# A change to a kernel

A Trainium2 kernel in raw Bass. Each change is traced through the code before it is run; then its result is given, and at the end why.

## The inputs

From the reference program:

~~~python
D_MODEL = 1024
BATCH = 1
SEQ = 512
DEPTH = 2
GRID_W = 64
CTX_LEN = 256
ROPE_BASE = 10000.0
ALPHA = (2 * DEPTH) ** 0.25
BETA = (8 * DEPTH) ** -0.25
N_EVEN = (DEPTH + 1) // 2
N_ODD = DEPTH // 2
Q_BLOCK = 128
EPS = 1e-5
NEG = -1e30
H_MLA = 8
MLA_NOPE = 64
MLA_ROPE = 32
MLA_V = 64
MLA_Q_LORA = 384
MLA_KV_LORA = 256
H_RET = 4
RET_DK = 128
RET_DV = 128
RET_CHUNK = 128
AB_IN = MLA_Q_LORA + MLA_KV_LORA + MLA_ROPE + 2 * H_RET * RET_DK + 2 * H_RET * RET_DV
AB_MIX = H_MLA * MLA_V + H_RET * RET_DV
H_M = 8
M_DK = 64
M_DV = 128
M_CHUNK = 64
CONV_W = 3
M_IN = 2 * H_M * M_DK + 2 * H_M * M_DV + 4 * H_M
M_MIX = H_M * M_DV
D_FF = -(-8 * D_MODEL // (3 * 256)) * 256
kernel_name = 'hybrid_mla_retention_mlstm_dit'
_drawn_inputs = setup_inputs
def setup_inputs(seed: int = 0) -> dict:
    key = jax.random.key(seed)
    ks = jax.random.split(key, 24)
    f32 = jnp.float32
    D = D_MODEL
    def nrm(k, shape, s):
        return s * jax.random.normal(k, shape, f32)
    ret_base = jnp.log1p(-(2.0 ** (-5.0 - jnp.arange(H_RET, dtype=f32))))
    f_lin = jnp.linspace(3.0, 6.0, H_M, dtype=f32)
    zeros_h = jnp.zeros((H_M,), f32)
    gate_base = jnp.stack([zeros_h, f_lin, zeros_h, f_lin])
    return {
        'x': nrm(ks[0], (BATCH, SEQ, D), 1.0),
        'c': nrm(ks[1], (BATCH, D), 1.0),
        'ctx': nrm(ks[2], (BATCH, CTX_LEN, D), 1.0),
        'c_ctx': nrm(ks[3], (D,), 1.0),
        'mod_w': nrm(ks[4], (DEPTH, D, 6 * D), 0.5 * D ** -0.5),
        'mod_b': nrm(ks[5], (DEPTH, 6 * D), 0.02),
        'ln_g': 1.0 + nrm(ks[6], (DEPTH, 2, D), 0.02),
        'ln_b': nrm(ks[7], (DEPTH, 2, D), 0.02),
        'ffn_w_in': nrm(ks[8], (DEPTH, D, 2 * D_FF), D ** -0.5),
        'ffn_w_out': nrm(ks[9], (DEPTH, D_FF, D), BETA * D_FF ** -0.5),
        'ab_w_in': nrm(ks[10], (N_EVEN, D, AB_IN), D ** -0.5),
        'mla_q_norm': 1.0 + nrm(ks[11], (N_EVEN, MLA_Q_LORA), 0.02),
        'mla_w_uq': nrm(ks[12], (N_EVEN, MLA_Q_LORA, H_MLA * (MLA_NOPE + MLA_ROPE)), MLA_Q_LORA ** -0.5),
        'mla_kv_norm': 1.0 + nrm(ks[13], (N_EVEN, MLA_KV_LORA), 0.02),
        'mla_w_ukv': nrm(ks[14], (N_EVEN, MLA_KV_LORA, H_MLA * (MLA_NOPE + MLA_V)), MLA_KV_LORA ** -0.5),
        'ret_log_decay': ret_base * (1.0 + nrm(ks[15], (N_EVEN, 2, H_RET), 0.05)),
        'ab_w_out': nrm(ks[16], (N_EVEN, AB_MIX, D), BETA * AB_MIX ** -0.5),
        'm_w_in': nrm(ks[17], (N_ODD, D, M_IN), D ** -0.5),
        'm_conv_w': nrm(ks[18], (N_ODD, CONV_W, 2 * H_M * M_DK), CONV_W ** -0.5),
        'm_conv_b': nrm(ks[19], (N_ODD, 2 * H_M * M_DK), 0.02),
        'm_gate_b': gate_base[None] + nrm(ks[20], (N_ODD, 4, H_M), 0.1),
        'm_norm_g': 1.0 + nrm(ks[21], (N_ODD, M_MIX), 0.02),
        'm_w_out': nrm(ks[22], (N_ODD, M_MIX, D), BETA * M_MIX ** -0.5),
    }
def setup_inputs(seed=0):
    import zlib
    import numpy as np
    out = dict(_drawn_inputs(seed))
    spreads = {}
    factors = {'ctx': 3.534,
     'c_ctx': 2.898,
     'mod_b': 4.931,
     'mla_q_norm': 8.0,
     'mla_w_uq': 8.0,
     'mla_kv_norm': 8.0,
     'mla_w_ukv': 3.29,
     'ret_log_decay': 3.245,
     'm_conv_b': 8.0,
     'm_norm_g': 8.0}
    for name, (base, spread) in spreads.items():
        noise = np.random.default_rng([zlib.crc32(name.encode()), seed]).standard_normal(out[name].shape)
        drawn = base * np.exp(spread * noise) if base else spread * noise
        out[name] = __import__('jax').numpy.asarray(drawn.astype(out[name].dtype))
    for name, factor in factors.items():
        out[name] = (out[name] * factor).astype(out[name].dtype)
    return out
~~~

## The kernel

This version passes the check below. Parts that the changes do not touch are left out, as marked.

~~~python
from contextlib import ExitStack
import numpy as np
import concourse.bass as bass
from concourse import mybir
F32 = mybir.dt.float32
F32R = mybir.dt.float32r
ALU = mybir.AluOpType
ACT = mybir.ActivationFunctionType
AX = mybir.AxisListType
P = 128
D = 1024
KD = D // P
# ... lines 13 to 87 left out
def build(nc, x, c, ctx, c_ctx, mod_w, mod_b, ln_g, ln_b, ffn_w_in, ffn_w_out, ab_w_in, mla_q_norm, mla_w_uq,
# ... lines 89 to 109 left out
    modc = sb("modc", [P, DEPTH, 6, KD, 2])
# ... lines 111 to 189 left out
    fcol = sb("fcol", [P, 2, LT, H_M], at=m1)
    negm = lnbuf[:, :, :].rearrange("p a t -> p (a t)")[:, 0:2 * LAT].rearrange("p (d t) -> p d t", d=2)
    ph = phase()
    wlo1 = sb("wlo1", [P, 2, UNIT], F32R, at=ph)
    gb = sb("gb", [P, 1], at=ph)
    qr = under(("qr", [P, 2, LAT], F32))
    cpad = sb("cpad", [P, 2, T + 4], at=ph)
    cacc = sb("cacc", [P, 2, T + 2], at=ph)
    li = sb("li", [P, 2, T], at=ph)
    lf = sb("lf", [P, 2, T], at=ph)
    gt = sb("gt", [P, 2, T], at=ph)
    gbc = sb("gbc", [P, 2, T], at=ph)
    wr = lf
    qx = sb("qx", [P, 2, LAT], F32R, at=ph)
    ph.close()
    ph = phase()
    _, wsp_out1 = under(("wsp_out1_pad", [P, 816], F32), ("wsp_out1", [P, 2, 2, UNIT], F32R))
    pe_ = sb("pe", [P, 2, 2, 2, LAT], at=ph)
    kw = sb("kw", [P, 2, 2, TT, P], at=ph)
    stt_ = sb("states", [P, 2, 2, LT, M_DV + 1], at=ph)
    hbt = sb("hbt", [P, 2, 2, 2, M_DV], at=ph)
    dab = sb("dab", [P, 2, 2, 2], at=ph)
    dcol = sb("dcol", [P, 2, 2, LT], at=ph)
    mst = sb("mst", [P, LT * H_M, 6], at=ph)
    mmv = sb("mmv", [P, LT * H_M, 2], at=ph)
    mrs = sb("mrs", [P, LT * H_M], at=ph)
    ph.close()
    m1.close()
    ph = phase()
    hhi = sb("hhi", [P, KD, T], F32R, at=ph)
    hlo_raw = under(("hlo_raw", [P, KD, T], F32))
    hlo = sb("hlo", [P, KD, T], F32R, at=ph)
    ZW = T + 4
    uhi, ulo = under(("uhi", [P, 8, T], F32R), ("ulo", [P, 8, T], F32R))
    zhi, zlo = sb("zhi", [P, KD, ZW], F32R, at=ph), sb("zlo", [P, KD, ZW], F32R, at=ph)
    wsplit = sb("wsplit", [P, RING, 2, UNIT], F32R, at=ph)
    sg = sb("sg", [P, 2, T], at=ph)
    hu = sb("hu", [P, 2, T], at=ph)
    late_c = sb("late_c", [P, 2, 2, 4], at=ph)
    ph.close()
    def w_part(s, part):
        return wsplit[:, (s + 2) % RING, part, :]
    def hidden(third, j):
        return (u0[:, 0, :], u0[:, 1, :]) if third == 0 and j == 0 else (uhi[:, j, :], ulo[:, j, :])
    ph = phase()
    orow = sb("orow", [P, LT, D], at=ph)
    ph.close()
    PS = [es.enter_context(nc.psum_tensor(f"ps{i}", [P, 1024], F32)) for i in range(4)]
    def half(i):
# ... lines 239 to 246 stand in the diff
    freed_by = []
    u = v = 0
    for stage, count in STAGES:
        NB[stage], UB[stage], SB[stage] = len(freed_by), u, v
        for _ in range(count):
            if stage.startswith("mod"):
                freed_by.append((True, u))
            else:
                freed_by.append((False, v))
                v += 1
            if not stage.startswith("ffn"):
                u += 1
    MOD_AT = {}
    for stage, _ in STAGES:
        if stage.startswith("mod"):
            MOD_AT[int(stage[3]), int(stage[4])] = len(MOD_AT) + 1
    FB = (SB["ffn0"], SB["ffn1"])
    FT = (0, N_FFN)
    JB = (0, FC)
    ZB = (0, KD + 3 * KD)
    NT = (T, LAT)
    SEGS = (((0, LAT, 0), (LAT, T, 1)), ((0, LAT, 0),))
    ALL_SEGS = SEGS[0]
# ... lines 270 to 276 stand in the diff
    def view(slot, k):
        return ring[:, slot, :].rearrange("p (k n) -> p k n", k=k)
    landed = [sem(f"landed{i}") for i in range(RING)]
    consts_in, tabs_in, x_in, wq_in, wkv_in, gate_in = (sem(s) for s in ("consts_in", "tabs_in", "x_in", "wq_in", "wkv_in", "gate_in"))
    unit_done = sem("unit_done")
    vec_T, vec_ev, scol_ok, xT_mm, xT_ev = (sem(s) for s in ("vec_T", "vec_ev", "scol_ok", "xT_mm", "xT_ev"))
    mod_row, mod_T = sem("mod_row"), sem("mod_T")
    mod_ev = sem("mod_ev")
    input_full, input_hi, input_lo, xa_done, gains_ok = (sem(s) for s in ("input_full", "input_hi", "input_lo", "xa_done", "gains_ok"))
    ln_sub, ln_subp = sem("ln_sub"), sem("ln_subp")
    ip_ev, sq_made, rms_mm, rms_ln, rms_ready, cq_norm = (sem(s) for s in ("ip_ev", "sq_made", "rms_mm", "rms_ln", "rms_ready", "cq_norm"))
    rope_mm, rope_ev, rope_done, rg_ready = (sem(s) for s in ("rope_mm", "rope_ev", "rope_done", "rg_ready"))
    strip_in, strip_exp = sem("strip_in"), sem("strip_exp")
    ret_s, ret_p, ret_o, ret_ev, ret_var, ret_rstd = (sem(s) for s in ("ret_s", "ret_p", "ret_o", "ret_ev", "ret_var", "ret_rstd"))
    mp_mm, mp_ev, mrope_mm, mrope_ev, mrope_done, qr_cp, kr_cp = (sem(s) for s in ("mp_mm", "mp_ev", "mrope_mm", "mrope_ev", "mrope_done", "qr_cp", "kr_cp"))
    att_s, att_nmx, att_exp, att_t, att_tA, att_tB, att_o, att_n = (sem(s) for s in ("att_s", "att_nmx", "att_exp", "att_t", "att_tA", "att_tB", "att_o", "att_n"))
    oT_mm, oT_hi, oT_ev, z_ev = sem("oT_mm"), sem("oT_hi"), sem("oT_ev"), sem("z_ev")
    ln_sq, ln_sum1, ln_sum2, ln_mm, ln_mean, ln_var, ln_rstd, ln_norm, x_new = (sem(s) for s in ("ln_sq", "ln_sum1", "ln_sum2", "ln_mm", "ln_mean", "ln_var", "ln_rstd", "ln_norm", "x_new"))
    z_hi, z_lo, z_cols, late_gate = (sem(s) for s in ("z_hi", "z_lo", "z_cols", "late_gate"))
    hi_made, lo_made, ffn_tile, silu_done, h_done, uhi_done, ulo_done = (sem(s) for s in ("hi_made", "lo_made", "ffn_tile", "silu_done", "h_done", "uhi_done", "ulo_done"))
    gate_w, gate_mm, gate_ev, f_ev, conv_done, silu_ev, vg_ev, pad_ok = (sem(s) for s in ("gate_w", "gate_mm", "gate_ev", "f_ev", "conv_done", "silu_ev", "vg_ev", "pad_ok"))
    ls_in, ls_ln, rows_ok, floor_in, floor_ok, tr_mm, tr_ev = (sem(s) for s in ("ls_in", "ls_ln", "rows_ok", "floor_in", "floor_ok", "tr_mm", "tr_ev"))
    row_zero, nx_hi, nx_lo, wr_in, wr_exp, qr_in, qx_hi, qx_lo, sel_ok = (sem(s) for s in ("row_zero", "nx_hi", "nx_lo", "wr_in", "wr_exp", "qr_in", "qx_hi", "qx_lo", "sel_ok"))
    m_kt, m_kw, m_mb, mexp, msel, m_qb, m_q, m_s, m_p, m_u, m_st = (sem(s) for s in ("m_kt", "m_kw", "m_mb", "mexp", "msel", "m_qb", "m_q", "m_s", "m_p", "m_u", "m_st"))
    m_o, m_num, mvar, mrstd, mn_done = (sem(s) for s in ("m_o", "m_num", "mvar", "mrstd", "mn_done"))
    eps_ok, ones_ok = sem("eps_ok"), sem("ones_ok")
    out_mm, out_st = sem("out_mm"), sem("out_st")
    out_ev = [sem("out_ev_even"), sem("out_ev_odd")]
    dve_step, act_step, pool_step = sem("dve_step"), sem("act_step"), sem("pool_step")
    F_COLS = [0, P, 2 * P, 3 * P, 4 * P, C_KR] + [C_RQ + P * i for i in range(4)] + [C_RK + P * i for i in range(4)]
    NF = len(F_COLS)
    RET_TILES = [(j, 0) for j in range(TT)] + [(j, 1) for j in range(LT, TT)]
    def ret_off(j, seg):
        return j * LAT if seg == 0 else TT * LAT + (j - LT) * CTX
    NP = H_M // 2
    def sel_head(h):
        return selx[0:NROW, h // 2, LAT + P * (h % 2):LAT + P * (h % 2 + 1)]
    def sel_pair(p):
        return selx[0:NROW, H_M // 2 + p // 2, LAT + P * (p % 2):LAT + P * (p % 2 + 1)]
    def order_tile(d, n):
        return n if d == 0 else LT - 1 - n
    def out_bank(i):
        return PS[2 + i % 2]
    M_SCALE, R_SCALE, A_SCALE = M_DK ** -0.5, RET_D ** -0.5, DQ ** -0.5
    N_ATT = H_MLA * TT
    MLA = [("q_rope", g) for g in range(H_MLA // QG)] + [(kind, i) for kind in ("q_nope", "k_nope") for i in range(H_MLA // 2)] \
        + [("values", i) for i in range(TT // 2)]
    M_MOD = 5
    def mla_pair(m):
        return PS[(0, 2, 1)[m % 3]]
# ... lines 327 to 337 left out
    def _(sp):
# ... lines 339 to 344 left out
        def mod_units(l, g):
            for k in range(KD):
                n = NB[f"mod{l}{g}"] + k
                slot_free(n)
                unit(n, ring[:, n % RING, :], mod_w[l, k * P:(k + 1) * P, g * D:(g + 1) * D])
        for g in range(2):
            mod_units(0, g)
# ... lines 352 to 373 left out
        mod_units(0, 3)
# ... lines 375 to 377 left out
            for c0, a, b in ((KV_NOPE, 0, NOPE), (KV_V, NOPE, NOPE + MLA_V)):
                dst = wukv[:, k, c0:c0 + H_MLA * (b - a)].rearrange("p (h d) -> p h d", h=H_MLA)
                sp.dma_start(dst, w_kv[k, :, :, a:b]).then_inc(wkv_in, 16)
        mod_units(0, 4)
        mod_units(0, 2)
        for l, g in ATT_MODS:
            mod_units(l, g)
        w_out = ab_w_out[0].rearrange("(k p) n -> p k n", p=P)
        for m in range(KD):
            n = NB["out0"] + m
            slot_free(n)
            unit(n, view(n % RING, KD), w_out[:, :, m * P:(m + 1) * P])
        def ffn_units(l):
            first = NB[f"ffn{l}"]
            w_up = ffn_w_in[l].rearrange("(k p) n -> p k n", p=P)
            w_dn = ffn_w_out[l].rearrange("(k p) n -> p k n", p=P)
            U = FB[l]
            for third, (j0, nj) in enumerate(THIRDS):
                start = 0
                if third == 0:
                    for s in range(4):
                        slot_free(first + s)
                        c0 = (j0 + s // 2) * P + (s % 2) * D_FF
                        n = (first + s) % RING
                        unit(n, view(n, KD), w_up[:, :, c0:c0 + P])
                    start = 1
                with sp.Fori(start, nj // 2) as it:
                    for s in range(4):
                        sp.wait_ge(lo_made, it * 4 + (U + s - RING + 1))
                        n = (first + s) % RING
                        unit(n, view(n, KD), w_up[:, :, bass.ds(it * (2 * P) + ((j0 + s // 2) * P + (s % 2) * D_FF), P)])
                U += 2 * nj
                with sp.Fori(0, 2) as it:
                    for s in range(4):
                        sp.wait_ge(lo_made, it * 4 + (U + s - RING + 1))
                        n = (first + s) % RING
                        dst = ring[:, n, 0:nj * P].rearrange("p (k n) -> p k n", k=nj)
                        unit(n, dst, w_dn[:, j0:j0 + nj, bass.ds(it * (4 * P) + s * P, P)])
                U += KD
        ffn_units(0)
        mod_units(1, 2)
        mod_units(1, 3)
        w_in = m_w_in[0].rearrange("(k p) n -> p k n", p=P)
        for i in range(N_IN1):
            n = NB["in1"] + i
            slot_free(n)
            if i < 8:
                unit(n, view(n % RING, KD), w_in[:, :, i * P:(i + 1) * P])
            elif i >= 16:
                unit(n, ring[:, n % RING, :], w_in[:, i - 16, C_MO:C_MO + H_M * M_DV])
# ... lines 428 to 434 stand in the diff
            slot_free(n)
            unit(n, view(n % RING, KD), w_out[:, :, m * P:(m + 1) * P])
        ffn_units(1)
        for t in range(LT):
            sp.wait_ge(out_ev[t % 2], t // 2 + 1)
            sp.dma_start(out[0, t * P:(t + 1) * P, :], orow[:, t, :]).then_inc(out_st, 16)
        sp.wait_ge(out_st, 16 * LT)
    @block.tensor
    def _(pe):
        pe.sem_inc(ffn_tile, TILE_CREDIT)
        def loaded(n):
            pe.wait_ge(landed[n % RING], 16 * (n // RING + 1))
        pe.wait_ge(consts_in, 16 * 13)
        pe.transpose(half(0)[:, 0:96], brow[0:96, :], ident[0:96, 0:96])
        pe.transpose(half(1)[:, 0:V_ROWS], vrow[0:V_ROWS, :], ident[0:V_ROWS, 0:V_ROWS]).then_inc(vec_T, 1)
        s_kv = scol[:, :].rearrange("p (v k) -> p k v", v=2)
        def mod_rows(l, g, pair, first=0, end=KD):
            for k in range(first, end):
                n = NB[f"mod{l}{g}"] + k
                loaded(n)
                for b in range(4):
                    mm = pe.matmul(pair[32 * b:32 * b + 2, 256 * b:256 * (b + 1)], s_kv[:, k, :], ring[:, n % RING, 256 * b:256 * (b + 1)],
                                   start=(k == 0), stop=(k == KD - 1))
                mm.then_inc(unit_done, 1)
        def mod_rows_stacked(l, g, bank, first=0, end=KD):
            for k in range(first, end):
                n = NB[f"mod{l}{g}"] + k
                loaded(n)
                for b in range(4):
                    mm = pe.matmul(bank[32 * b:32 * b + 2, 0:256], s_kv[:, k, :], ring[:, n % RING, 256 * b:256 * (b + 1)],
                                   start=(k == 0), stop=(k == KD - 1))
                mm.then_inc(unit_done, 1)
        def mod_columns(l, g, pair):
            pe.wait_ge(mod_row, MOD_AT[l, g])
            for b in range(KD):
                mm = pe.transpose(pair[:, 2 * b:2 * b + 2], mrow[0:2, b * P:(b + 1) * P], ident[0:2, 0:2])
            mm.then_inc(mod_T, 1)
        pe.wait_ge(scol_ok, 1)
        mod_rows(0, 0, PS[3], 0, 2)
        pe.wait_ge(x_in, 16 * 2)
        for k in range(KD):
            b = 1 + k % 2
            if k >= 2:
                pe.wait_ge(xT_ev, k - 1)
            for t in range(TT):
                mm = pe.transpose(PS[b][:, t * P:(t + 1) * P], xin[:, t, k * P:(k + 1) * P], ident)
            mm.then_inc(xT_mm, 1)
            if k + 2 < KD:
                mod_rows(0, 0, PS[3], k + 2, k + 3)
            else:
# ... lines 485 to 487 left out
        mod_columns(0, 0, PS[3])
        mod_rows(0, 1, PS[0], 5, KD)
        mod_columns(0, 1, PS[0])
# ... lines 491 to 525 left out
        for f in range(NF):
# ... lines 527 to 536 left out
            if f == 3:
                pe.wait_ge(mod_ev, MOD_AT[0, 0])
# ... lines 539 to 585 left out
        def ret_values(h):
# ... lines 587 to 589 left out
            else:
                pe.wait_ge(rg_ready, 3)
                pe.wait_ge(mod_ev, MOD_AT[0, 3])
# ... lines 593 to 604 left out
        mod_columns(0, 3, PS[2])
# ... lines 606 to 616 left out
        for m, (kind, i) in enumerate(MLA):
            pair = mla_pair(m)
            if m == 1:
                mod_columns(0, 4, PS[1])
            if m == 2:
                pe.wait_ge(mod_ev, MOD_AT[0, 4])
# ... lines 623 to 650 left out
            if m == len(MLA) - 1:
                mod_columns(0, 2, PS[3])
        def att_scores(it):
            h, t = divmod(it, TT)
            if it >= 2:
                pe.wait_ge(att_exp, it - 1)
            else:
                pe.wait_ge(mp_ev, len(MLA))
            if t == 0:
                pe.wait_ge(qr_cp, h + 1)
                pe.wait_ge(kr_cp, h + 1)
            for a, b, _ in (ALL_SEGS if t < LT else ALL_SEGS[1:]):
                mm = pe.matmul(PS[it % 2][:, a:b], qh[0:DQ, h, t * P:(t + 1) * P], kh[0:DQ, h, a:b], start=True, stop=True)
            mm.then_inc(att_s, 1)
        def att_transpose(it):
            t = it % TT
            pe.wait_ge(att_exp, it + 1)
            if it >= 1:
                pe.wait_ge(att_tA, lat_items(it - 1))
                pe.wait_ge(att_tB, it)
            for j in range(0 if t < LT else LT, TT):
                mm = pe.transpose(PS[2][:, j * P:(j + 1) * P], pa[:, it % 2, j * P:(j + 1) * P], ident)
            mm.then_inc(att_t, 1)
        def att_values(it):
            h, t = divmod(it, TT)
            pe.wait_ge(att_tA, lat_items(it))
            pe.wait_ge(att_tB, it + 1)
            if it >= 1:
                pe.wait_ge(att_n, it)
            else:
                pe.wait_ge(mod_ev, MOD_AT[0, 2])
            j0 = 0 if t < LT else LT
            for j in range(j0, TT):
                mm = pe.matmul(half(6)[:, 0:MLA_V], paT[:, it % 2, j * P:(j + 1) * P],
                               va[:, j, h * MLA_V:(h + 1) * MLA_V], start=(j == j0), stop=(j == TT - 1))
            mm.then_inc(att_o, 1)
        for i in range(N_ATT + 2):
            if i < N_ATT:
                att_scores(i)
            if i >= 2:
                att_values(i - 2)
            if 1 <= i <= N_ATT:
                att_transpose(i - 1)
            q, k = divmod(i - ATT_MOD_FIRST, ATT_MOD_STEP)
            if 0 <= q < len(ATT_MODS):
                if k == 0:
                    pe.wait_ge(mod_ev, MOD_AT[ATT_MODS[q - 1] if q else (0, 2)])
                if k < KD:
                    mod_rows_stacked(*ATT_MODS[q], half(7), k, k + 1)
                if k == ATT_MOD_STEP - 1:
                    mod_columns(*ATT_MODS[q], half(7))
        def out_projection(l, source, h_hi, h_lo, wsp):
            for c in range(KD):
                if c >= 4:
# ... lines 705 to 716 stand in the diff
            for m in range(KD):
                if m < 4:
                    pe.wait_ge(oT_ev, KD * l + 5 + m)
                else:
                    pe.wait_ge(z_ev, ZB[l] + m - 3)
                split_unit(f"out{l}", m)
                for k in range(KD):
                    if m == 0:
                        pe.wait_ge(oT_ev, KD * l + k + 1)
                    w_hi, w_lo = (wsp[:, a, m % 2, k * P:(k + 1) * P] for a in range(2))
                    mm = project(op_pair(m), w_hi, w_lo, h_hi[:, k, :], h_lo[:, k, :], k == 0, k == KD - 1, SEGS[l])
                mm.then_inc(unit_done, 1)
        def ln_with_mod(i, z, first, second=None):
            pe.wait_ge(z_ev, z - 1)
            mod_rows(*first, PS[2], 0, 3)
            ln_sums(i)
            mod_rows(*first, PS[2], 3, KD)
            if second:
                pe.wait_ge(z_ev, z)
                mod_rows(*second, PS[3], 0, 3)
            mod_columns(*first, PS[2])
            if second:
                mod_rows(*second, PS[3], 3, KD)
                mod_columns(*second, PS[3])
            pe.wait_ge(mod_ev, MOD_AT[second or first])
        def ln_sums(i):
            l = i // 2
            for q, (src, ready, count) in enumerate(((s1, ln_sum1, i + 1), (s2, ln_sum2, KD * (i + 1)))):
                pe.wait_ge(ready, count)
                for a, b, _ in SEGS[l]:
                    mm = pe.matmul(ln_pairs(i)[q][:, a:b], ones, src[:, a:b], start=True, stop=True)
                mm.then_inc(ln_mm, 1)
        def ffn(l):
            U, J = FB[l], JB[l]
            z0 = ZB[l] + KD
            for third, (j0, nj) in enumerate(THIRDS):
                def tile(s, k, hi, lo, last):
                    return project(PS[s], w_part(s, 0)[:, k * P:(k + 1) * P], w_part(s, 1)[:, k * P:(k + 1) * P], hi, lo, k == 0, last, SEGS[l])
                def late_tile(s, k):
                    ws = slice(k * P, (k + 1) * P)
                    for w, z, st, sp_ in ((0, zhi, k == 0, False), (0, zlo, False, False), (1, zhi, False, k == KD - 1)):
                        for a, b, at in LATE_MM[l]:
                            mm = pe.matmul(PS[s][:, at:at + b - a], w_part(s, w)[:, ws], z[:, k, a:b], start=st, stop=sp_)
                    return mm
                if third == 0:
                    pe.wait_ge(z_cols, l + 1)
                    for s in range(4):
                        pe.wait_ge(lo_made, U + s + 1)
                        if s == 2:
                            pe.wait_ge(ln_mean, 2 * l + 1)
# ... lines 767 to 917 left out
                    js = (LT, LT + 1) if n == 0 else (order_tile(d, n - 1),)
                    bank, at = (half(2 + d), (M_DV + 1) * n) if n < LT - 1 else (half(0), (M_DV + 1) * d)
                    for j in js:
                        for b in range(2):
                            rows = slice(M_DK * b, M_DK * (b + 1))
                            mm = pe.matmul(bank[rows, at:at + M_DV + 1], kw[:, p % 2, d, j, rows], mv[:, j, 2 * p + b, :],
                                           start=(j == js[0]), stop=(j == js[-1]))
            mm.then_inc(m_u, 1)
        def m_values(i):
            p, c = divmod(i, LT)
            if i < 2:
                pe.wait_ge(vg_ev, 8)
            else:
                pe.wait_ge(m_num, i - 1)
            if c == 0:
                pe.wait_ge(m_st, p + 1)
            cols = slice(c * P, (c + 1) * P)
            def dst(b, d):
                at = 512 * b + (M_DV + 1) * d
                return out_bank(i)[:, at:at + M_DV + 1]
            for d in range(2):
                n = order_tile(d, c)
                for b in range(2):
                    rows = slice(M_DK * b, M_DK * (b + 1))
                    pe.matmul(dst(b, d), qs[rows, p % 2, d, cols], stt_[rows, p % 2, d, n, :], start=(d == 0), stop=False,
                              skip_group_check=True)
            for d in range(2):
                for b in range(2):
                    mm = pe.matmul(dst(b, d), pe_[:, p % 2, b, d, cols], mv[:, c, 2 * p + b, :], start=False, stop=True,
                                   skip_group_check=True)
            mm.then_inc(m_o, 1)
        key_rows(0)
        max_rows(0, 0)
        query_rows(0)
        max_rows(0, 1)
        m_scores(0)
        m_updates(0)
        for p in range(1, NP + 1):
            i = LT * (p - 1)
            if p < NP:
                key_rows(p)
                max_rows(p, 0)
            m_values(i)
            if p < NP:
                query_rows(p)
                max_rows(p, 1)
            m_values(i + 1)
            if p < NP:
                m_scores(p)
            m_values(i + 2)
# ... lines 968 to 974 stand in the diff
        pe.wait_ge(ln_rstd, 4)
        for k in range(KD):
            pe.wait_ge(x_new, k + 1)
            for t in range(LT):
                mm = pe.transpose(PS[t][:, k * P:(k + 1) * P], xT[:, k, t * P:(t + 1) * P], ident)
                if k == KD - 1:
                    mm.then_inc(out_mm, 1)
    @block.scalar
    def _(act):
        steps = 0
        def step(ins):
            nonlocal steps
            steps += 1
            ins.then_inc(act_step, 1)
            act.wait_ge(act_step, steps)
        rows = [(c[0], V_C, 8), (c_ctx, V_CC, 8), (ln_g.rearrange("l s n -> (l s n)"), V_LG, 32),
                (ln_b.rearrange("l s n -> (l s n)"), V_LB, 32), (mla_q_norm[0], V_QN, KQ), (mla_kv_norm[0], V_KVN, KKV),
                (m_conv_w[0].rearrange("w n -> (w n)"), V_CW, 24), (m_conv_b[0], V_CB, 8), (m_norm_g[0], V_NG, 8)]
        act.dma_start(kc[:, :], consts[:, 0:K_BASE]).then_inc(consts_in, 16)
        for src, at, nr in rows:
            act.dma_start(vrow[at:at + nr, :], src.rearrange("(r n) -> r n", n=P)).then_inc(consts_in, 16)
        for l in range(DEPTH):
            act.dma_start(brow[48 * l:48 * l + 48, :], mod_b[l].rearrange("(r n) -> r n", n=P)).then_inc(consts_in, 16)
        act.dma_start(vrow[V_ROWS:P, :], consts[V_ROWS:P, 0:P]).then_inc(consts_in, 16)
        act.dma_start(xin[:, 0:LT, :], x[0].rearrange("(t p) n -> p t n", p=P)).then_inc(x_in, 16)
        act.dma_start(xin[:, LT:TT, :], ctx[0].rearrange("(t p) n -> p t n", p=P)).then_inc(x_in, 16)
        act.wait_ge(vec_ev, 1)
        act.activation(scol[:, :], vcol[:, V_C:V_C + 16], ACT.Silu).then_inc(scol_ok, 1)
        def split_high(stage, i, w_hi, width=UNIT):
            n = NB[stage] + i
            act.wait_ge(landed[n % RING], 16 * (n // RING + 1))
            if i >= 2:
                act.wait_ge(unit_done, UB[stage] + i - 1)
            act.activation(w_hi[:, i % 2, :], ring[:, n % RING, :], ACT.Copy).then_inc(hi_made, 1)
        def next_input(i, hi, raw, scale, bias, ready, first, split=None):
            segs = ALL_SEGS if i < 3 else SEGS[1]
            split_after = {0: (0, 1), 2: (6, 7)}.get(i)
            for k in range(KD):
                act.wait_ge(ready, first + k + 1)
                for a, b, v in segs:
                    ins = act.activation(raw[:, k, a:b], xT[:, k, a:b], ACT.Identity, bias=bias(k, v), scale=scale(k, v))
                ins.then_inc(input_full, 1)
                act.wait_ge(input_full, KD * i + k + 1)
                act.activation(hi[:, k, 0:b], raw[:, k, 0:b], ACT.Copy).then_inc(input_hi, 1)
                if split_after is None:
                    split(k)
                elif k in split_after:
                    split(split_after.index(k))
        act.wait_ge(mod_ev, MOD_AT[0, 1])
        next_input(0, hx[:, 0], hx_raw[:, 1], lambda k, v: modc[:, 0, 1, k, v:v + 1], lambda k, v: modc[:, 0, 0, k, v:v + 1],
# ... lines 1025 to 1300 left out
        for i in range(18, N_IN1):
            split_high("in1", i, whi1)
        act.wait_ge(unit_done, UB["in1"] + N_IN1)
# ... lines 1304 to 1343 left out
    def _(dve):
# ... lines 1345 to 1365 left out
        def mod_rows_stacked(l, g, bank):
            dve.wait_ge(unit_done, UB[f"mod{l}{g}"] + KD)
            for b in range(4):
                ins = dve.tensor_copy(mrow[:, 256 * b:256 * (b + 1)], bank[32 * b:32 * b + 2, 0:256])
            ins.then_inc(mod_row, 1)
        def mod_columns(l, g, pair):
            dve.wait_ge(mod_T, MOD_AT[l, g])
            src = pair[:, 0:16].rearrange("p (b v) -> p v b", v=2)
            at = 48 * l + KD * g
            for v in range(2):
                dst = modc[:, l, g, :, :].rearrange("p b v -> p v b")[:, v, :]
                if g in (1, 4):
                    ins = dve.scalar_tensor_tensor(dst, src[:, v, :], 1.0, modb[:, at:at + KD], ALU.add, ALU.add)
                else:
                    ins = dve.tensor_tensor(dst, src[:, v, :], modb[:, at:at + KD], ALU.add)
            ins.then_inc(mod_ev, 1)
        mod_rows(0, 0, PS[3])
        mod_columns(0, 0, PS[3])
        mod_rows(0, 1, PS[0])
        mod_columns(0, 1, PS[0])
# ... lines 1386 to 1391 left out
        def gains(i):
            l, g0 = ((0, 3), (1, 0), (1, 3))[i]
            for v in range(2):
                sc, sh = modc[:, l, g0 + 1, :, v], modc[:, l, g0, :, v]
                dve.tensor_tensor(gain[:, i, 0, :, v], sc, vcol[:, V_LG + KD * i:V_LG + KD * (i + 1)], ALU.mult)
                step(dve.tensor_tensor(gain[:, i, 1, :, v], sc, vcol[:, V_LB + KD * i:V_LB + KD * (i + 1)], ALU.mult))
                ins = dve.tensor_tensor(gain[:, i, 1, :, v], gain[:, i, 1, :, v], sh, ALU.add)
            ins.then_inc(gains_ok, 1)
# ... lines 1400 to 1460 left out
        mod_columns(0, 3, PS[2])
# ... lines 1462 to 1471 left out
            for t in range(TT):
                ins = dve.bn_stats(rst[:, h * TT + t, :], rv[:, t, h * RET_D:(h + 1) * RET_D])
            if h == 2:
                mod_rows(0, 4, PS[1])
        step(ins)
        for i in range(H_RET * TT):
            ins = dve.bn_aggr(rmv[:, i, :], rst[:, i, :])
        ins.then_inc(ret_var, 1)
        mod_columns(0, 4, PS[1])
        dve.wait_ge(mod_ev, MOD_AT[0, 4])
        gains(0)
        def ret_norm(first, count):
            items = [(i, rg[:, i % TT, (i // TT) * P:(i // TT + 1) * P], rv[:, i % TT, (i // TT) * P:(i // TT + 1) * P])
                     for i in range(first, first + count)]
            for i, gate, o in items:
                ins = dve.scalar_tensor_tensor(gate, o, rmv[:, i, 0:1], gate, ALU.subtract, ALU.mult)
            step(ins)
            for i, gate, o in items:
                ins = dve.tensor_scalar(gate, gate, rrs[:, i:i + 1], None, ALU.mult)
        for g in range(H_MLA // QG):
            rope(g, half(6 + g), qrope[:, g, 0:LAT], cosM, mtmp, 0, P, mrope_mm, mrope_ev, mrope_done)
            dve.wait_ge(mrope_done, g + 1)
        dve.wait_ge(ret_rstd, 1)
        for h in range(H_MLA):
            at = ROPE * (h % QG)
            dve.tensor_copy(qh[NOPE:DQ, h, :], qrope[at:at + ROPE, h // QG, :]).then_inc(qr_cp, 1)
            ret_norm(3 * h, 3)
        mod_rows(0, 2, PS[3])
        mod_columns(0, 2, PS[3])
        def att_max(it):
            dve.wait_ge(att_s, it + 1)
            a = 0 if it % TT < LT else LAT
            dve.tensor_reduce(nmx[:, it:it + 1], PS[it % 2][:, a:T], AX.X, ALU.max, negate=True).then_inc(att_nmx, 1)
        def att_copy(it):
            dve.wait_ge(att_t, it + 1)
            if it >= 2:
                dve.wait_ge(att_o, it - 1)
            dve.tensor_copy(paT[:, it % 2, LAT:T], PS[2][:, LAT:T]).then_inc(att_tB, 1)
        def att_norm(it):
            h, t = divmod(it, TT)
            dve.wait_ge(att_o, it + 1)
            step(dve.reciprocal(den[:, 1, it:it + 1], den[:, 0, it:it + 1]))
            dve.tensor_scalar(att[:, t, h * MLA_V:(h + 1) * MLA_V], half(6)[:, 0:MLA_V], den[:, 1, it:it + 1],
                              None, ALU.mult).then_inc(att_n, 1)
        for i in range(N_ATT + 2):
            if i < N_ATT:
                att_max(i)
            if 1 <= i <= N_ATT:
                att_copy(i - 1)
# ... lines 1521 to 1531 stand in the diff
                                               ALU.mult, ALU.add)
            ins.then_inc(z_ev, 1)
        def ln_sum(i, m, z):
            nt = NT[i // 2]
            dve.wait_ge(z_ev, z)
            if m == 0:
                ins = dve.tensor_copy(s1[:, 0:nt], xT[:, m, 0:nt])
            else:
                ins = dve.tensor_tensor(s1[:, 0:nt], s1[:, 0:nt], xT[:, m, 0:nt], ALU.add)
            if m == KD - 1:
                ins.then_inc(ln_sum1, 1)
            else:
                step(ins)
        def layer_norm(i, parts=None, mod=None, mod2=None, between=None):
            nt = NT[i // 2]
            dve.wait_ge(ln_mm, 2 * i + 2)
            dve.wait_ge(ln_mean, i + 1)
            step(dve.scalar_tensor_tensor(s2[:, 0:nt], ln_pairs(i)[1][:, 0:nt], 1.0 / D, s1[:, 0:nt], ALU.mult, ALU.subtract))
            dve.tensor_scalar(s2[:, 0:nt], s2[:, 0:nt], 0.0, EPS, ALU.max, ALU.add).then_inc(ln_var, 1)
            def centre(k):
                dve.tensor_tensor(xT[:, k, 0:nt], xT[:, k, 0:nt], lnm[:, 0:nt], ALU.subtract).then_inc(ln_sub, 1)
            for k in range(LEAD):
                centre(k)
            dve.wait_ge(ln_rstd, i + 1)
            for k in range(KD):
                if k < SUB_DVE:
                    dve.wait_ge(ln_sub, SUB_DVE * i + k + 1)
                else:
                    dve.wait_ge(ln_subp, (KD - SUB_DVE) * i + k - SUB_DVE + 1)
                dve.tensor_tensor(xT[:, k, 0:nt], xT[:, k, 0:nt], lnr[:, 0:nt], ALU.mult).then_inc(ln_norm, 1)
                if k + LEAD < SUB_DVE:
                    centre(k + LEAD)
                if parts and k >= 2:
                    low_chunk(i + 1, k - 2, *parts)
                if between:
                    between(k)
                if mod and k == 2:
                    mod_rows(*mod, PS[2])
                if mod and k == 6:
                    mod_columns(*mod, PS[2])
            if parts:
                if mod2:
                    mod_rows(*mod2, PS[3])
                low_chunk(i + 1, KD - 2, *parts)
                if mod2:
                    mod_columns(*mod2, PS[3])
                low_chunk(i + 1, KD - 1, *parts)
        def late_low(l, m):
            dve.wait_ge(z_hi, KD * l + m + 1)
            for a, b, v in SEGS[l]:
# ... lines 1582 to 1786 left out
            step(ins)
            for b in range(2):
                at = 512 * b + M_DV + 1
                cols_ = slice((2 * p + b) * M_DV, (2 * p + b + 1) * M_DV)
                ins = dve.scalar_tensor_tensor(hb[:, c, cols_], out_bank(i)[:, at:at + M_DV], dd[:, b, 1:2], hbt[:, i % 2, b, 0, :],
                                               ALU.mult, ALU.add)
            ins.then_inc(m_num, 1)
        def m_stats(i):
            p, c = divmod(i, LT)
            dve.wait_ge(m_num, i + 1)
            for h in (2 * p, 2 * p + 1):
                ins = dve.bn_stats(mst[:, h * LT + c, :], hb[:, c, h * M_DV:(h + 1) * M_DV])
            return ins
        def m_aggregate(p):
            for j in range(2 * p * LT, (2 * p + 2) * LT):
                ins = dve.bn_aggr(mmv[:, j, :], mst[:, j, :])
            ins.then_inc(mvar, 1)
        m_keys(0)
        m_queries(0)
        m_weigh(0)
        m_states(0)
        for p in range(1, NP + 1):
            i = LT * (p - 1)
            if p < NP:
                m_keys(p)
            m_denominators(i)
            if p >= 2:
                step(m_stats(i - 1))
                m_aggregate(p - 2)
            if p < NP:
                m_queries(p)
            m_denominators(i + 1)
            m_stats(i)
            if p < NP:
                m_weigh(p)
            m_denominators(i + 2)
            m_stats(i + 1)
            if p < NP:
                m_states(p)
            m_denominators(i + 3)
            m_stats(i + 2)
        step(m_stats(LT * NP - 1))
        m_aggregate(NP - 1)
        dve.wait_ge(mrstd, NP)
        for h in (H_M - 2, H_M - 1):
            for t in range(LT):
                j = h * LT + t
                dst = hb[:, t, h * M_DV:(h + 1) * M_DV]
                ins = dve.tensor_scalar(dst, dst, mmv[:, j, 0:1], mrs[:, j:j + 1], ALU.subtract, ALU.mult)
        step(ins)
# ... lines 1837 to 1846 stand in the diff
            dve.wait_ge(out_mm, t + 1)
            dve.tensor_copy(orow[:, t, :], PS[t][:, :]).then_inc(out_ev[t % 2], 1)
    @block.gpsimd
    def _(pool):
        def scale_chunk(k):
            pool.wait_ge(input_full, k + 1)
            pool.tensor_scalar(xT[:, k, 0:T], xT[:, k, 0:T], ALPHA, None, ALU.mult).then_inc(xa_done, 1)
        def residual_chunk(i, k):
            nt = NT[(i + 1) // 2]
            pool.wait_ge(input_full, KD * (i + 1) + k + 1)
            pool.tensor_scalar(xT[:, k, 0:nt], xT[:, k, 0:nt], again[:, KD * i + k:KD * i + k + 1],
                               again[:, 32 + KD * i + k:32 + KD * i + k + 1], ALU.mult, ALU.add).then_inc(xa_done, 1)
        def layer_norm(i):
            nt = NT[i // 2]
            pool.wait_ge(ln_mean, i + 1)
            for k in range(SUB_DVE, KD):
                pool.tensor_tensor(xT[:, k, 0:nt], xT[:, k, 0:nt], lnm[:, 0:nt], ALU.subtract).then_inc(ln_subp, 1)
        def split_low(stage, i, w_hi, w_lo):
            n = NB[stage] + i
            pool.wait_ge(hi_made, SB[stage] + i + 1)
            pool.tensor_tensor(w_lo[:, i % 2, :], ring[:, n % RING, :], w_hi[:, i % 2, :].bitcast(F32),
                               ALU.subtract).then_inc(lo_made, 1)
        def ffn_low(l, u, s, width):
            pool.wait_ge(hi_made, u)
            pool.tensor_tensor(w_part(s, 1)[:, 0:width], ring[:, (NB[f"ffn{l}"] + s) % RING, 0:width],
                               w_part(s, 0)[:, 0:width].bitcast(F32), ALU.subtract).then_inc(lo_made, 1)
        def out_projection(l, wsp):
            split_low(f"out{l}", 0, wsp[:, 0], wsp[:, 1])
            split_low(f"out{l}", 1, wsp[:, 0], wsp[:, 1])
            for m in range(KD):
                if m + 2 < KD:
                    split_low(f"out{l}", m + 2, wsp[:, 0], wsp[:, 1])
                else:
                    ffn_low(l, FB[l] + m + 2 - KD + 1, m + 2 - KD, UNIT)
                ln_sum(2 * l, m)
            for v in (2, 3):
                ffn_low(l, FB[l] + v + 1, v, UNIT)
            layer_norm(2 * l)
        def ln_sum(i, m):
            nt = NT[i // 2]
            pool.wait_ge(ln_sq, KD * i + m + 1)
            if m == 0:
                pool.tensor_copy(s2[:, 0:nt], sq[:, 0, 0:nt]).then_inc(ln_sum2, 1)
            else:
                pool.wait_ge(ln_sum2, KD * i + m)
                pool.tensor_tensor(s2[:, 0:nt], s2[:, 0:nt], sq[:, m % 2, 0:nt], ALU.add).then_inc(ln_sum2, 1)
        def ffn(l):
            def low(u, s, width):
                ffn_low(l, u, s, width)
            full = sum(2 * nj + KD for _, nj in THIRDS[:2]) + 2 * THIRDS[2][1]
# ... lines 1897 to 1939 left out
        for i in range(2, N_IN1):
# ... lines 1941 to 2001 left out
~~~

## The check

Each version is built for the chip and then run in the instruction-level simulator with its race detector on. The run must end, and the outputs must be finite and agree with the reference within bounds. A version can fail by a data race, a semaphore race, a deadlock, NaN or inf, wrong values, a read of memory that it has not written, or a refusal by the build. The simulator fills memory that was never written with NaN and refuses most reads of bytes that still belong to an earlier tile.

## Change 1, to the kernel above

~~~diff
--- before.py
+++ after.py
@@ -239,8 +239,8 @@
         return PS[i // 2][:, 512 * (i % 2):512 * (i % 2) + 512]
     N_IN0, N_OUT, N_FFN, N_IN1 = 22, KD, sum(2 * nj + KD for _, nj in THIRDS), 24
     STAGES = (("mod00", KD), ("mod01", KD), ("in0", N_IN0), ("mod03", KD), ("mod04", KD), ("mod02", KD), ("mod10", KD),
-              ("mod11", KD), ("mod05", KD), ("mod15", KD), ("out0", N_OUT), ("ffn0", N_FFN), ("mod12", KD), ("mod13", KD), ("in1", N_IN1),
-              ("mod14", KD), ("out1", N_OUT), ("ffn1", N_FFN))
+              ("mod11", KD), ("mod05", KD), ("mod14", KD), ("mod15", KD), ("out0", N_OUT), ("ffn0", N_FFN), ("mod12", KD), ("mod13", KD), ("in1", N_IN1),
+              ("out1", N_OUT), ("ffn1", N_FFN))
     NB = {}
     UB = {}
     SB = {}
@@ -270,7 +270,7 @@
     LATE_MM = (((0, LAT, 0), (LAT, ZW, 512)), ((0, 256, 0), (256, LAT + 2, 512)))
     LATE_TOKENS = (((0, LAT, 0, 0), (LAT, T, 512, 1)), ((0, 256, 0, 0), (256, LAT, 512, 0)))
     LATE_COL = (T, 512 + 256)
-    ATT_MODS, ATT_MOD_FIRST, ATT_MOD_STEP = ((1, 0), (1, 1), (0, 5), (1, 5)), 4, 10
+    ATT_MODS, ATT_MOD_FIRST, ATT_MOD_STEP = ((1, 0), (1, 1), (0, 5), (1, 4), (1, 5)), 3, 9
     H_CREDIT = 2
     U_CREDIT = 2
     TILE_CREDIT = 2
@@ -428,7 +428,6 @@
             else:
                 g, q = (i - 8) // 4, (i - 8) % 4
                 unit(n, view(n % RING, 2), w_in[:, 2 * q:2 * q + 2, C_MV + g * 512:C_MV + (g + 1) * 512])
-        mod_units(1, 4)
         w_out = m_w_out[0].rearrange("(k p) n -> p k n", p=P)
         for m in range(KD):
             n = NB["out1"] + m
@@ -705,12 +704,10 @@
                     pe.wait_ge(oT_ev, KD * l + c - 3)
                 if l == 1 and c < 2:
                     pe.wait_ge(mn_done, NP - 1 + c)
-                if l == 1 and c == 1:
-                    mod_columns(1, 4, half(1))
                 if l == 1 and c == 2:
                     pe.wait_ge(m_num, LT * NP)
-                if c == 3:
-                    pe.wait_ge(mod_ev, MOD_AT[(1, 4) if l else ATT_MODS[-1]])
+                if l == 0 and c == 3:
+                    pe.wait_ge(mod_ev, MOD_AT[ATT_MODS[-1]])
                 for t in range(NT[l] // P):
                     mm = pe.transpose(op_pair(c)[:, t * P:(t + 1) * P], source(c, t), ident)
                 mm.then_inc(oT_mm, 1)
@@ -968,7 +965,6 @@
             if p < NP:
                 m_updates(p)
             m_values(i + 3)
-        mod_rows_stacked(1, 4, half(1))
         out_projection(1, lambda c, t: mo[:, t, c * P:(c + 1) * P], hT1, hlo_out1, wsp_out1)
         ffn(1)
         ln_sums(3)
@@ -1521,11 +1517,12 @@
             if i >= 2:
                 att_norm(i - 2)
             q, k = divmod(i - ATT_MOD_FIRST, ATT_MOD_STEP)
-            if 0 <= q < len(ATT_MODS) and k == KD:
+            if 0 <= q < len(ATT_MODS) and k == KD - 1:
                 mod_rows_stacked(*ATT_MODS[q], half(7))
-            if 1 <= q <= len(ATT_MODS) and k == 0:
-                mod_columns(*ATT_MODS[q - 1], half(7))
+            if 0 <= q < len(ATT_MODS) and k == ATT_MOD_STEP - 1:
+                mod_columns(*ATT_MODS[q], half(7))
         gains(1)
+        gains(2)
         def z_update(l, g, m, pair):
             for a, b, v in SEGS[l]:
                 ins = dve.scalar_tensor_tensor(xT[:, m, a:b], pair[:, a:b], modc[:, l, g, m, v:v + 1], xT[:, m, a:b],
@@ -1837,10 +1834,6 @@
         cols = slice((H_M - 2) * M_DV, H_M * M_DV)
         dve.wait_ge(mn_done, NP - 1)
         dve.tensor_tensor(mo[:, :, cols], mo[:, :, cols], hb[:, :, cols], ALU.mult).then_inc(mn_done, 1)
-        mod_rows_stacked(1, 4, half(1))
-        mod_columns(1, 4, half(1))
-        dve.wait_ge(mod_ev, MOD_AT[1, 4])
-        gains(2)
         out_projection(1, hT1, hlo_out1)
         ffn(1)
         for t in (1, 3):
~~~

### Trace

1. The hunks, in order.
 - STAGES: "mod14" moves from after "in1" to between "mod05" and "mod15". This alters NB, UB, freed_by and MOD_AT.
 - ATT_MODS gains (1, 4) as its fourth entry. The first index goes from 4 to 3 and the step from 10 to 9.
 - SP: `mod_units(1, 4)` before the out1 loads is removed.
 - PE out_projection: `mod_columns(1, 4, half(1))` at c == 1 is removed, and the c == 3 wait on mod_ev now applies to l == 0 only.
 - PE: `mod_rows_stacked(1, 4, half(1))` after the last m_values is removed.
 - DVE attention loop: row copies move to k == KD - 1, column reads move to k == ATT_MOD_STEP - 1 of the same q, and `gains(2)` is added after `gains(1)`.
 - DVE tail: the mod (1, 4) copy, its columns, the mod_ev wait and `gains(2)` are removed.

2. Numbering. STAGES gives MOD_AT: (0,0)=1, (0,1)=2, (0,3)=3, (0,4)=4, (0,2)=5, (1,0)=6, (1,1)=7, (0,5)=8, (1,4)=9, (1,5)=10, (1,2)=11, (1,3)=12. ATT_MODS is (1,0), (1,1), (0,5), (1,4), (1,5), the same order. SP walks `for l, g in ATT_MODS`, so its units also follow STAGES. The counts of mod_row, mod_T and mod_ev agree with the issue order.

3. Does the ring shift? The ffn Fori bodies load four units per trip into `(first + s) % RING` and wait `it * 4 + (U + s - RING + 1)`, which is consistent with RING = 4. Eight more units ahead of out0 leave every slot index unchanged. SB counts only non-mod stages, so U and lo_made values stay. UB["out0"] rises by 8, matching eight extra unit_done increments by PE before out0. UB["out1"] is unchanged: mod14 still precedes it. The first four out1 units now wait on lo_made of in1 units 20 to 23, which are split by `for i in range(2, N_IN1)` on the pool. Closed by freed_by.

4. Does the attention loop fit? T is 512 + 256 = 768, so TT = 6, N_ATT = 48 and i runs 0 to 49.
 - q = 0: rows at i = 3 to 10, columns at i = 11.
 - q = 1: k = 0 at i = 12.
 - q = 3, which is (1,4): rows at 30 to 37, columns at 38.
 - q = 4: rows at 39 to 46, columns at 47.
 All fall inside the loop.

5. Can DVE and PE block each other at k = 7? At i = 10, DVE runs att_max(10), att_copy(9) and att_norm(8), then waits for `unit_done >= UB + KD`. PE in trip 10 issues att_scores(10), att_values(8), att_transpose(9), then unit 7. att_values(8) needs att_n >= 8, from att_norm(7) in DVE trip 9. att_transpose(9) needs att_tB >= 9, from att_copy(8), also trip 9. PE needs nothing that DVE places after its wait, so unit 7 is reached.

 At i = 11, PE's mod_columns waits mod_row >= 6, incremented in DVE trip 10, and DVE then waits mod_T >= 6. At i = 12, PE's k == 0 wait needs mod_ev >= 6, incremented in DVE trip 11. At the last, i = 47, the values are 10 and 10. No cycle appears.

6. PSUM in that loop. half(7) is PS[3][:, 512:1024], and att_values uses half(6), another bank. The transposes overwrite half(7) only after mod_row, carried by the last DVE copy. The next row matmuls wait mod_ev, carried by the last DVE read. The first use waits `MOD_AT[(0, 2)]` = 5, which covers the earlier reads of PS[3]. mrow is rewritten in DVE trip 19, after mod_T >= 6 was met in trip 11. The bank is ordered on both sides.

7. Removed waits in out_projection for l = 1. At c == 1 `pe.wait_ge(mn_done, NP - 1 + c)` remains, which needs the DVE mo product at the tail. At c == 2 `m_num >= LT * NP` remains, covering out_bank reads of PS[2] and PS[3]. The deleted c == 3 wait guarded the (1,4) traffic in half(1), now gone. What op_pair maps to is left out. For l = 0, `MOD_AT[ATT_MODS[-1]]` is 10, met by DVE in trip 47.

8. Early landing of out1. Its units no longer wait for mod14 matmuls after the last m_values, so ACT may split them into wsp_out1 sooner. Where ACT calls split_high("out1", ...) is left out. In the earlier version, placing that call ahead of any ACT work the last m_values needs would have blocked for ever, so it stands after that work. The body of `under`, which places wsp_out1, is left out; this stays open.

9. Operands of the moved `gains(2)`. The function has
 `l, g0 = ((0, 3), (1, 0), (1, 3))[i]`
 and
 `sc, sh = modc[:, l, g0 + 1, :, v], modc[:, l, g0, :, v]`.
 For i = 2 this gives l = 1, g0 = 3: sc is modc[:, 1, 4] and sh is modc[:, 1, 3].

 Question: who has written each by the end of the attention loop? modc[:, 1, 4] was written by mod_columns(1, 4) at i = 38, and later att_norm steps wait on dve_step, so it is there.

 modc[:, 1, 3] is written only by mod_columns(1, 3). Its weights are loaded by `mod_units(1, 3)`, which SP issues after `ffn_units(0)`; its MOD_AT is 12, while mod_ev stands at 10 here. PE and DVE would produce it around the layer norm after ffn0, through the `second` and `mod2` arguments. The removed call stood at the tail behind `dve.wait_ge(mod_ev, MOD_AT[1, 4])`, then 12, which came after (1,3). The move dropped that dependence.

10. Following it. `ins = dve.tensor_tensor(gain[:, i, 1, :, v], gain[:, i, 1, :, v], sh, ALU.add)` runs with i = 2 for v = 0 and v = 1. modc is `sb("modc", [P, DEPTH, 6, KD, 2])`, with a separate column set per (l, g), and no printed line before this fills (1, 3). The simulator leaves NaN there, so gain[:, 2, 1] becomes NaN in all eight columns. Nothing printed recomputes gains(2): the tail call is deleted. next_input applies such a bias to whole chunks, so the last ffn input and the output would follow. DVE reads modc[:, 1, 3] before DVE itself writes it, with steps between, so this is not a cross-engine race. It is deterministic on every schedule.

11. gains_ok. It is incremented once per gains call, so it reaches 3 earlier. A consumer waiting for 3 passes early and still reads the bad shift. The wait lines are left out; the count is unchanged, so no hang comes from it.

12. Weighing. The renumbering, banks and attention schedule hold. Step 8 is possible at most. Step 9 is certain: the added `gains(2)` adds a shift column set never written at that point. The cause is an unwritten read; with unwritten memory filled by NaN, the expected first symptom is NaN at the DVE add into gain[:, 2, 1]. If the simulator names the read itself, the label would be the unwritten read. The forecast is NaN on the way.

Verdict before the run: it produces NaN or inf (chance of passing: 4 in 100).

### Result

The version read memory that it had not written, or went out of bounds.

~~~text
RuntimeError: Attempt to read data for sbuf tensor modc (id: 13) accessed memory that's uninitialized
~~~

## Trying a fix

Step 9 found it: the uninitialized read of `modc` is `sh`, `modc[:, 1, 3]`, in the moved `gains(2)`, with `mod_ev` at 10 of the 12 needed. A repair must delay that call; the printed DVE tail, with a wait for `MOD_AT[1, 3]`, suffices.

~~~diff
--- before.py
+++ after.py
@@ -1523,5 +1523,4 @@
                 mod_columns(*ATT_MODS[q], half(7))
         gains(1)
-        gains(2)
         def z_update(l, g, m, pair):
             for a, b, v in SEGS[l]:
@@ -1835,4 +1834,6 @@
         dve.wait_ge(mn_done, NP - 1)
         dve.tensor_tensor(mo[:, :, cols], mo[:, :, cols], hb[:, :, cols], ALU.mult).then_inc(mn_done, 1)
+        dve.wait_ge(mod_ev, MOD_AT[1, 3])
+        gains(2)
         out_projection(1, hT1, hlo_out1)
         ffn(1)
~~~

The wait for 12 puts both column sets, (1, 3) and (1, 4), before the reads, and `gains_ok` still ends at 3. The increments come from work before the tail, so a new deadlock is unlikely. The early landing of the out1 units, left open in step 8, is the main risk: the first fault may have hidden a race over `wsp_out1`. A pass is still the likelier outcome. Chance of passing: 77 in 100.

The patched version passed the check.

The run confirms that the shift group is written by the tail and that the version passes; on a chip the patched version was not run. The patch cures the fault. It gives up only the early `gains(2)`. "A repair must delay that call" is too strong, since filling (1, 3) sooner would also do. "The increments come from work before the tail" rests on left-out lines.

## Why change 1 failed

The deciding rule, each operand written before its first read, comes from the code and the message. Before the change, the tail call stood behind `dve.wait_ge(mod_ev, MOD_AT[1, 4])`, which in the old order came after (1, 3). On a chip the early call would add whatever bytes stood there to the shift gain, and no printed line recomputes it, so a chip would be harmed (not run).

The trace in hindsight. The cause was found, but the symptom forecast, NaN on the way, was not the one met: the run stopped at the read. Step 9 decided it, by listing which groups `gains(2)` reads and which are filled by then.

Step 10: "so gain[:, 2, 1] becomes NaN in all eight columns" is false; the read was refused before the sum reached `gain[:, 2, 1]`; the products before it had already been written to `gain`. Step 12 repeats it in "NaN at the DVE add", though it named the refused read as the alternative.

Step 3 rested on an inferred `RING = 4` and on `slot_free`, whose body is left out. Steps 7, 8 and 11 rested on left-out lines (`op_pair`, the ACT split of out1, the `gains_ok` waits). The patched version keeps the renumbering, the earlier out1 loads and the other removed waits, so the simulator raised nothing against them.

To carry over. When a call that combines several computed groups moves earlier, list every group it reads and check that each has been written before the new position.
